# A change to a kernel

A Trainium2 kernel in raw Bass. Each change is traced through the code before it is run; then its result is given, and at the end why.

## The inputs

From the reference program:

~~~python
D_MODEL = 1024
BATCH = 1
SEQ = 256
DEPTH = 1
GRID_W = 64
CTX_LEN = 256
RMS_EPS = 1e-6
SHORT_CONV = 3
D_HYENA = 512
HYENA_ORDER = 2
HYENA_EMB_BANDS = 16
HYENA_EMB_DIM = 1 + 2 * HYENA_EMB_BANDS
HYENA_FILTER_HIDDEN = 64
HYENA_DECAY_TARGET = 1e-2
HYENA_MIN_DECAY = math.log(HYENA_DECAY_TARGET) / 1.5
HYENA_MAX_DECAY = math.log(HYENA_DECAY_TARGET) / 0.3
MLSTM_HEADS = 4
MLSTM_HEAD_DIM = 128
D_MLSTM = MLSTM_HEADS * MLSTM_HEAD_DIM
MLSTM_CHUNK = 128
N_BRANCHES = 2
HY_COLS = (HYENA_ORDER + 1) * D_HYENA
ML_COLS = 4 * D_MLSTM
GATE_COLS = 4 * MLSTM_HEADS
MERGE_COLS = N_BRANCHES * D_MODEL
ML_START = HY_COLS
GATE_START = ML_START + ML_COLS
MERGE_START = GATE_START + GATE_COLS
D_IN_PROJ = MERGE_START + MERGE_COLS
N_EXPERTS = 16
EC_CAPACITY_FACTOR = 2
D_FF_EXPERT = 2 * D_MODEL
DEPTH_2 = 2
N_HEADS = 8
N_KV_HEADS = 2
HEAD_DIM = 64
GQA_GROUP = N_HEADS // N_KV_HEADS
ATTN_WIDTH = N_HEADS * HEAD_DIM
KV_WIDTH = N_KV_HEADS * HEAD_DIM
WINDOW = 128
def setup_inputs(seed=0):
    out = dict(first_inputs(seed))
    for name, value in second_inputs(seed + 1).items():
        if name != "x":
            out[name + "_2"] = value
    return out
def setup_inputs(seed=0):
    import zlib
    import numpy as np
    out = dict(_drawn_inputs(seed))
    spreads = {}
    factors = {'b_ada': 2.824,
     'norm_mix_g': 7.892,
     'norm_ffn_g': 39.789,
     'hy_f_b1': 8.0,
     'hy_f_b2': 6.321,
     'ml_norm_g': 200.0,
     'b_gate_2': 8.0,
     'attn_sink_2': 27.794,
     'ctx': 8.0,
     'c_ctx': 8.0,
     'b_in': 4.137,
     'ml_conv': 8.0}
    for name, (base, spread) in spreads.items():
        noise = np.random.default_rng([zlib.crc32(name.encode()), seed]).standard_normal(out[name].shape)
        drawn = base * np.exp(spread * noise) if base else spread * noise
        out[name] = __import__('jax').numpy.asarray(drawn.astype(out[name].dtype))
    for name, factor in factors.items():
        out[name] = (out[name] * factor).astype(out[name].dtype)
    return out
~~~

## The kernel

This version passes the check below. Parts that the changes do not touch are left out, as marked.

~~~python
from contextlib import ExitStack
import numpy as np
import concourse.bass as bass
from concourse import mybir
from concourse.alu_op_type import AluOpType as ALU
F32 = mybir.dt.float32
F32R = mybir.dt.float32r
U32 = mybir.dt.uint32
ACT = mybir.ActivationFunctionType
X = mybir.AxisListType.X
P = 128
D = 1024
KD = D // P
T = 256
TT = T // P
ROW = 64
HYC = 512
ORDERS = 2
HID = 64
# ... lines 20 to 24 left out
DFE = 2 * D
# ... lines 26 to 61 left out
COLS, N_COLS = offsets(("c", 16), ("g_mix", 8), ("g_ffn", 8), ("b_hy", 12), ("b_q", 4), ("b_k", 4), ("b_o", 4),
# ... lines 63 to 66 left out
FILT, N_FILT = offsets(("z", T), ("w1", HID), ("w2", 2 * HID), ("w3", 4 * HYC), ("decay", TT * HYC))
TABS, N_TABS = offsets(("dft", 2 * TT * T), ("idft", 2 * TT * T), ("causal", 2 * 384))
# ... lines 69 to 93 left out
def build(nc, d):
    with ExitStack() as ctx:
        def sb(name, shape, dt=F32):
            return ctx.enter_context(nc.sbuf_tensor(name, shape, dt))
        signals = {}
        def sig(name):
            if name not in signals:
                signals[name] = ctx.enter_context(nc.semaphore(name))
            return signals[name]
        with nc.sbuf_tensor("ring_lo", [P, RING, SLOT], F32R) as ring_lo:
            pass
        ring = sb("ring", [P, RING, SLOT])
        cols = sb("cols", [P, N_COLS])
        lcols = sb("lcols", [P, N_LCOLS])
        const = sb("const", [P, 2 * P + T])
        ident, ones, iota = const[:, 0:P], const[:, P:2 * P], const[:, 2 * P:]
        x_tok = sb("x_tok", [P, TT, D])
        area_n = sb("area_n", [P, 4096])
        area_h = sb("area_h", [P, 4096])
        ada_rows = sb("ada_rows", [P, 3, 512])
# ... lines 114 to 117 left out
        silu_c = sb("silu_c", [P, KD, 32])
        wgate = sb("wgate", [P, KD, 16])
# ... lines 120 to 122 left out
        fin_rows = sb("fin_rows", [P, D])
        with ExitStack() as first:
            def early(name, n, dt=F32):
                return first.enter_context(nc.sbuf_tensor(name, [P, n], dt))
            tables = early("tables", N_TABS)
            spectra = early("spectra", ORDERS * 2 * TT * HYC)
            hy_a = early("hy_a", 8 * T)
# ... lines 130 to 132 left out
        with nc.sbuf_tensor("ring_b", [P, RING, SLOT], F32) as ring_b:
            pass
        with nc.sbuf_tensor("w_hi", [P, SPLITS, SLOT], F32R) as w_hi:
# ... lines 136 to 139 left out
        with nc.sbuf_tensor("hid_area", [P, 8 * T], F32) as hid_area:
# ... lines 141 to 143 left out
        with nc.sbuf_tensor("att_r", [P, 4096], F32R) as att_r:
            pass
        att_area = sb("att_area", [P, 4096])
        with nc.sbuf_tensor("scan_area", [P, 4368], F32) as scan_area:
            pass
        tabs2 = sb("tabs2", [P, N_TABS2])
        with nc.sbuf_tensor("expert_area", [P, 2560], F32) as expert_area:
            pass
        mixer_area = sb("mixer_area", [P, 2560])
        ps = ctx.enter_context(nc.psum_tensor("ps", [P, 8, 512], F32))
        def bank(i):
            return ps[:, i, :]
        def col(name, i=0, n=1, rows=P):
            return cols[0:rows, COLS[name] + i:COLS[name] + i + n]
# ... lines 158 to 160 left out
        cn = area_n[:, 2048:].rearrange("p (t d) -> p t d", t=TT)
# ... lines 162 to 172 left out
        r = Region(tables, 0, N_TABS)
# ... lines 174 to 186 left out
        filt = tail[:, 0:N_FILT]
        r = Region(tail, 0, 2 * TT * H * VW)
        v_tok = r.take(2 * TT, H, VW)
        z_tok = tail[:, 0:TT * HYC].rearrange("p (t c) -> p t c", t=TT)
        raw_at = r.at
        raw = tail[:, raw_at:raw_at + 2048].rearrange("p (c t) -> p c t", c=4)
        yt = tail[:, raw_at:raw_at + 2048].rearrange("p (c t) -> p c t", c=4)
        r = Region(tail, raw_at, raw_at + 2048)
        ee = r.take(2, TT, T)
        inter = r.take(TT, 2 * VW)
        den = r.take(TT, 2)
        hsq = tail[:, raw_at:raw_at + 1024].rearrange("p (h e) -> p h e", h=TT * H)
        r = Region(scan_area, 0, 4368)
        hy_b = r.take(4, T)
        oT = r.take(H, T)
        mrow = r.take(2, T)
        zrow = r.take(T)
        kw = r.take(TT, 2, P)
        states = r.take(2 * H, VW)
        def hy(c):
            return hy_a[:, c * T:(c + 1) * T] if c < 8 else hy_b[:, c - 8, :]
        wg_wide = scan_area[:, 2816:3840].rearrange("p (k g h) -> p k g h", k=KD, g=4)
        r = Region(lcols, 0, N_LCOLS)
        gcols = r.take(4, 2, TT, H)
        mcols = r.take(8)
        hstat = stat[:, 0:2, :].rearrange("p a b -> p (a b)")
        gtmp = area_h[:, 2048:4096].rearrange("p (t d) -> p t d", t=TT)
        sq1 = hy_a[:, 0:D]
        half_dft = hy_a[:, D:D + 2 * TT * P].rearrange("p (j t c) -> p j t c", j=2, t=TT)
        h2T = area_h[:, 0:2048].rearrange("p (k t) -> p k t", k=KD)
        r = Region(area_h, 0, 2048)
        bdiag = r.take(NE, CAP)
        scat = r.take(T)
        r = Region(area_h, 2048, 4096)
        sel = r.take(TT, NE * CAP)
        aff = r.take(TT, NE)
        esum = r.take(TT)
        affT = r.take(T)
        topv = r.take(NE * 2)
        topf = r.take(NE * 2)
        rep = r.take(2, 4, CAP)
        igcols = r.take(2, NE)
        xe = r.take(KD, CAP)
        grow2 = area_n[:, 3072:4096]
        gtmp2 = xn
        zeros = expert_area[:, 0:512]
        grow = expert_area[:, 1024:1024 + D]
        r = Region(expert_area, 0, 2560)
        sa = r.take(512)
        hid_e = r.take(512)
        hTe = r.take(4, P)
        ye = r.take(D)
        sq = expert_area[:, 0:D]
        norm_row = area_n[:, 2048:3072]
        r = Region(area_n, 3072, 4096)
        sa2 = r.take(2, T)
        hid = r.take(2, T)
        r = Region(hid_area, 0, 8 * T)
        qk = r.take(TT, 10, 64)
        rtmp = r.take(4, TT, 80)
        pooledT = hid_area[:, 0:4 * T].rearrange("p (g t) -> p g t", g=4)
        r = Region(mixer_area, 0, 2560)
        p_tok = r.take(TT, 512)
        q2T = r.take(4, T)
        k2T = r.take(T)
        v2 = vbias[:, 0:TT * P].rearrange("p (t e) -> p t e", t=TT)
        mst = r.take(TT, 4, 8)
        sgate = area_h[:, :].rearrange("p (k g t) -> p k g t", k=KD, g=2)
        att = att_area[:, :].rearrange("p (t h k) -> p t h k", t=TT, h=8)
        r = Region(att_r, 0, 4096)
        mixT = r.take(2, 4, T)
        a2T = r.take(2, 4, T)
        mT = (u_hi, u_lo)
        def upper_part(n):
            return att_r[:, 0:SLOT] if n in ALONE else w_hi[:, PLACE[n] % SPLITS, :]
        attT = area_n[:, :].rearrange("p (k h q) -> p k h q", k=TT, h=8)
        rope = tabs2[:, 0:32].rearrange("p (f t c) -> p f t c", f=2, t=TT)
        amask = tabs2[:, TABS2["amask"]:TABS2["pool"]].rearrange("p (t k) -> p t k", t=TT)
        poolm = tabs2[:, TABS2["pool"]:].rearrange("p (g s t) -> p g s t", g=4, s=TT)
        pool_w = lcols[:, LCOLS["pool_w"]:].rearrange("p (g e) -> p g e", g=4)
# ... lines 267 to 273 stand in the diff
                sp.dma_start(half[:, s:s + 2, :].rearrange("p s n -> p (s n)"),
                             d["stream"][n]).then_inc(sig(f"pair_loaded{pair}"), 16)
            for i in range(PAIRS):
                load(i, i)
            with sp.Fori(1, FIRST_SLOTS // RING) as rev:
                for i in range(PAIRS):
                    sp.wait_ge(sig("slot_used"), rev * RING + (2 * i + 2 - RING))
                    load(i, rev * PAIRS + i)
            sp.wait_ge(sig("z_done"), ORDERS)
            def load_four(q, n):
                half = (ring_b, ring)[q // 2]
                s = q % 2 * 4
                sp.dma_start(half[:, s:s + 4, :].rearrange("p s n -> p (s n)"),
                             d["experts"][n]).then_inc(sig(f"quad_loaded{q}"), 16)
            for q in range(QUADS):
                if q >= 2:
                    sp.wait_ge(sig("slot_used"), FIRST_SLOTS - RING + 4 * (q - 2) + 4)
                load_four(q, q)
            with sp.Fori(1, NE * EXPERT_SLOTS // (2 * RING)) as rev:
                for q in range(QUADS):
                    sp.wait_ge(sig("slot_used"), rev * (2 * RING) + (FIRST_SLOTS - 2 * RING + 4 * q + 4))
                    load_four(q, rev * QUADS + q)
            with sp.Fori(0, LAYERS * LAYER_SLOTS // RING) as rev:
                for i in range(PAIRS):
                    sp.wait_ge(sig("slot_used"), rev * RING + (LAYERS_AT - RING + 2 * i + 2))
                    load(i, rev * PAIRS + (FIRST_SLOTS // 2 + i))
            for t in range(TT):
                sp.wait_ge(sig("out_ready"), t + 1)
                sp.dma_start(d["out"][:, t, :], x_tok[:, t, :]).then_inc(sig("stored"), 16)
            sp.wait_ge(sig("stored"), TT * 16)
# ... lines 304 to 322 stand in the diff
                    A.activation(stat[:, 2, 0:1], col("eps"), ACT.Sqrt)
                for t in range(TT):
                    if source is not None:
                        act.wait_ge(source, before + t + 1)
                    step(A.activation(scratch, src[:, t, :], ACT.Square, accum_out=stat[:, at, t:t + 1]))
                    A.activation(stat[:, at, 2 + t:3 + t], stat[:, at, t:t + 1], ACT.Sqrt, scale=1.0 / D,
                                 bias=col("eps")).then_inc(ready, 1)
            act.wait_ge(sig("filt_loaded"), 32)
            A.activation(silu_c[:, :, 0:2], cols[:, 0:16].rearrange("p (k s) -> p k s", s=2),
                         ACT.Silu).then_inc(sig("silu_ready"), 1)
            for n, h in enumerate((hid1, hid2)):
                act.wait_ge(sig("arg_ready"), n + 1)
                rows = (n + 1) * HID
                A.activation(h[0:rows, :], arg[0:rows, :], ACT.Sin).then_inc(sig("hid_ready"), 1)
            act.wait_ge(sig("filt_out_loaded"), 32)
            w3_minus = filt[HID:2 * HID, FILT["w3"] + 2 * HYC:FILT["decay"]]
            A.activation(w3_minus, w3_minus, ACT.Copy, scale=-1.0).then_inc(sig("hid_ready"), 1)
            act.wait_ge(sig("x_loaded"), 16)
            root_mean_square(step, x_tok, sq1, 0, sig("rms_ready"))
            act.wait_ge(sig("ctx_loaded"), 16)
            act.wait_ge(sig("rms_ready"), TT)
            root_mean_square(step, cn, sq1, 1, sig("rms_ready"))
            for o in range(ORDERS):
                act.wait_ge(sig("spec_ready"), o + 1)
# ... lines 347 to 352 stand in the diff
            act.wait_ge(sig("mod1_ready"), 1)
            for k in range(0, KD, 2):
                act.wait_ge(sig("hT_ps"), KD - 1)
                for s in range(2):
                    last = A.activation(hT[:, k, s * T:(s + 1) * T], ps[:, k, s * T:(s + 1) * T], ACT.Identity,
                                        scale=mod1[:, s, k:k + 1], bias=ada_cols[:, s, k:k + 1])
                last.then_inc(sig("hT_ready_a"), 1)
            def unit_ready(n):
                act.wait_ge(sig("unit_ready"), n + 1)
                return bank(n % 4 if n < 31 else 34 - n if n < 33 else 6 + n % 2)
            def to_conv(n, c, bias, width):
                b = unit_ready(n)
                if c >= 4:
                    act.wait_ge(sig("conv_done"), c - 3)
                A.activation(raw[:, c % 4, 0:width], b[:, 0:width], ACT.Identity,
                             bias=bias).then_inc(sig("unit_kept"), 1)
            b = unit_ready(0)
            for g in range(4):
                last = A.copy(gates[0:H, g, :], b[32 * g:32 * g + H, :])
            last.then_inc(sig("unit_kept"), 1)
            for h in range(H):
                to_conv(1 + h, h, col("b_k", h), 2 * T)
            act.wait_ge(sig("gates_biased"), 1)
            step(A.activation(lnb[0:H, :, :], g_forget[0:H], ACT.Abs))
            step(A.activation(lnb[0:H, :, :], lnb[0:H, :, :], ACT.Exp, scale=-1.0))
            A.activation(lnb[0:H, :, :], lnb[0:H, :, :], ACT.Ln,
                         bias=col("one", rows=H)).then_inc(sig("softplus_ready"), 1)
            for h in range(H):
                to_conv(5 + h, 4 + h, col("b_q", h), T)
            act.wait_ge(sig("gate_rows"), 1)
            act.wait_ge(sig("softplus_ready"), 1)
            A.activation(g_in[0:H, :, T:], g_in[0:H, :, T:], ACT.Exp)
            A.activation(lnb[0:H, :, :], lnb[0:H, :, :], ACT.Exp, scale=-1.0).then_inc(sig("softplus_ready"), 1)
            for h in range(H):
                act.wait_ge(sig("conv_done"), h + 1)
                A.activation(kT[:, h, :], kT[:, h, :], ACT.Silu).then_inc(sig("k_ready"), 1)
            for h in range(H):
                act.wait_ge(sig("conv_done"), 4 + h + 1)
                A.activation(qT[:, h, :], qT[:, h, :], ACT.Silu).then_inc(sig("q_ready"), 1)
            for h in range(H):
                b = unit_ready(9 + h)
                A.activation(oT[:, h, :], b[:, 0:T], ACT.Sigmoid, bias=col("b_o", h)).then_inc(sig("unit_kept"), 1)
            for c in range(12):
                to_conv(13 + c, 8 + c, col("b_hy", c), T)
            act.wait_ge(sig("gcols_ps"), 1)
            def merge_gates(*units):
                for n in units:
                    b, m = unit_ready(n), n - 25
                    A.activation(merge[:, m // 2, m % 2, :], b[:, 0:T], ACT.Sigmoid,
                                 bias=col("b_merge", m)).then_inc(sig("unit_kept"), 1)
            merge_gates(*range(25, 31))
            for h in range(H):
                act.wait_ge(sig("state_ps"), h + 1)
                A.copy(states[:, 2 * h:2 * h + 2, :],
                       bank(6)[:, 0:2 * VW].rearrange("p (s e) -> p s e", s=2)).then_inc(sig("state_kept"), 1)
            for h in range(H):
                act.wait_ge(sig("gaps_ready"), h + 1)
                A.activation(ee, ee, ACT.Exp, scale=-1.0).then_inc(sig("decay_ready"), 1)
                act.wait_ge(sig("inter_ps"), h + 1)
                if h >= 1:
                    act.wait_ge(sig("head_done"), h)
                for t in range(TT):
                    for s in range(2):
                        last = A.activation(inter[:, t, s * VW:(s + 1) * VW], bank(t)[:, s * VW:(s + 1) * VW],
                                            ACT.Copy, scale=gcols[:, 1, s, t, h:h + 1])
                last.then_inc(sig("inter_kept"), 1)
            merge_gates(31, 32)
            for o in range(ORDERS):
                act.wait_ge(sig("z_ps"), o + 1)
                if o >= 1:
                    act.wait_ge(sig("signal_ps"), o)
                A.copy(z_tok, ps[:, 4:6, :]).then_inc(sig("z_kept"), 1)
                if o == 0:
                    act.wait_ge(sig("hsum_ready"), 1)
                    A.activation(hstat, hstat, ACT.Sqrt, scale=1.0 / P, bias=col("eps")).then_inc(sig("hrms_ready"), 1)
                    merge_gates(33, 34, 35, 36)
                else:
                    merge_gates(37, 38, 39, 40)
            act.wait_ge(sig("grow_ps"), 1)
            A.copy(grow, ps[:, 4:6, :].rearrange("p b n -> p (b n)")).then_inc(sig("grow_ready"), 1)
            A.activation(stat[:, 2, 0:1], col("eps"), ACT.Sqrt)
            for t in range(TT):
                act.wait_ge(sig("x1_ready"), t + 1)
                step(A.activation(xn[:, t, :], x_tok[:, t, :], ACT.Square, accum_out=stat[:, 0, t:t + 1]))
                A.activation(stat[:, 0, 2 + t:3 + t], stat[:, 0, t:t + 1], ACT.Sqrt, scale=1.0 / D,
# ... lines 438 to 481 left out
            root_mean_square(step, x_tok, sq, 0, sig("rms_ready"), sig("x2_ready"))
            for l in range(LAYERS):
                def square(n, t):
# ... lines 485 to 488 left out
                    step(A.activation(xn[:, t, :], x_tok[:, t, :], ACT.Square, accum_out=stat[:, 0, t:t + 1]))
                    A.activation(stat[:, 0, 2 + t:3 + t], stat[:, 0, t:t + 1], ACT.Sqrt, scale=1.0 / D,
# ... lines 491 to 611 left out
            root_mean_square(step, x_tok, xn[:, 0, :], 0, sig("rms_ready"), sig("h_ready"), LAYERS * 3 * TT)
        @block.vector
        def _(dve):
            V = nc.vector
            step = Link(dve, sig("dve_step"))
            V.memset(silu_c[:, :, :], 0.0).then_inc(sig("cleared"), 1)
            V.memset(ada_rows[:, :, :], 0.0).then_inc(sig("cleared"), 1)
            V.memset(wg_wide, 0.0).then_inc(sig("cleared"), 1)
# ... lines 620 to 639 left out
            dve.wait_ge(sig("filt_loaded"), 32)
# ... lines 641 to 643 left out
            dve.wait_ge(sig("filt_out_loaded"), 32)
            dve.wait_ge(sig("cleared"), 3)
            V.tensor_copy(wg_wide[:, :, :, 0:H],
                          wgate[:, :, :].rearrange("p k (g h) -> p k g h", g=4)).then_inc(sig("cleared"), 1)
            decay = filt[:, FILT["decay"]:].rearrange("p (t c) -> p t c", t=TT)
            dve.wait_ge(sig("filt_out_loaded"), 32)
# ... lines 650 to 666 left out
            dve.wait_ge(sig("x_loaded"), 16)
            normalize(step, sig("rms_ready"), 0, 0, x_tok, xn, sig("norm_ready"))
            butterflies(0)
            dve.wait_ge(sig("ctx_loaded"), 16)
            normalize(step, sig("rms_ready"), TT, 1, cn, cn, sig("norm_ready"))
            butterflies(1)
            def ada_row(r, b):
                dve.wait_ge(sig("ada_ps"), r + 1)
                V.tensor_tensor(ada_rows[:, r, :], bank(b), ada_rows[:, r, :], ALU.add).then_inc(sig("ada_row"), 1)
# ... lines 676 to 682 left out
            dve.wait_ge(sig("ada_bias_loaded"), 64)
# ... lines 684 to 698 left out
            V.tensor_tensor(gates[0:H], gates[0:H], cols[0:H, COLS["b_gate"]:COLS["b_gate"] + 4].unsqueeze(2)
# ... lines 700 to 769 left out
            dve.wait_ge(sig("tabs_loaded"), 16)
# ... lines 771 to 851 left out
            def first_sum(t):
                dve.wait_ge(sig("mixed1_ps"), t + 1)
                step(V.tensor_tensor(gtmp[:, t, :], two_banks(4 + 2 * t), grow, ALU.mult))
                V.tensor_tensor(x_tok[:, t, :], x_tok[:, t, :], gtmp[:, t, :], ALU.add).then_inc(sig("x1_ready"), 1)
            def second_norm(t):
                dve.wait_ge(sig("rms_ready"), 2 * TT + t + 1)
                step(V.reciprocal(stat[:, 0, t:t + 1], stat[:, 0, 2 + t:3 + t]))
                V.tensor_scalar(xn[:, t, :], x_tok[:, t, :], stat[:, 0, t:t + 1], None,
# ... lines 860 to 932 left out
            for t in range(TT):
                dve.wait_ge(sig("moe_ps"), t + 1)
                step(V.tensor_tensor(gtmp2[:, t, :], two_banks(2 * t), grow2, ALU.mult))
                V.tensor_tensor(x_tok[:, t, :], x_tok[:, t, :], gtmp2[:, t, :], ALU.add).then_inc(sig("x2_ready"), 1)
            def final_norm(before, done):
                for t in range(TT):
                    dve.wait_ge(sig("rms_ready"), before + t + 1)
                    step(V.reciprocal(stat[:, 0, t:t + 1], stat[:, 0, 2 + t:3 + t]))
                    V.scalar_tensor_tensor(x_tok[:, t, :], x_tok[:, t, :], stat[:, 0, t:t + 1], fin_rows[:, :],
# ... lines 942 to 944 left out
            for l in range(LAYERS):
                def norm(n, t):
# ... lines 947 to 950 left out
                    V.scalar_tensor_tensor(xn[:, t, :], x_tok[:, t, :], stat[:, 0, t:t + 1], norm_row,
# ... lines 952 to 957 left out
                def add_ffn(done, t):
                    dve.wait_ge(sig("down_step"), done * DOWN_STEPS - 1 + t)
                    V.scalar_tensor_tensor(x_tok[:, t, :], two_banks(2 * t), 0.5, x_tok[:, t, :],
                                           ALU.mult, ALU.add).then_inc(sig("h_ready"), 1)
                def add_mixer(done, t):
                    dve.wait_ge(sig("mixer_ps"), (done - 1) * TT + t + 1)
                    V.tensor_tensor(x_tok[:, t, :], two_banks(2 * t), x_tok[:, t, :],
# ... lines 965 to 1112 left out
        def _(pe):
# ... lines 1114 to 1145 left out
            def ada_turn(r, b):
                pe.wait_ge(sig("const_loaded"), 16)
                pe.wait_ge(sig("ada_row"), r + 1)
                for q in range(4):
                    turn(bank(b)[:, q * P:(q + 1) * P], ada_rows[:, r, q * P:(q + 1) * P],
                         ready=sig("ada_T_ps") if q == 3 else None)
            pe.wait_ge(sig("filt_loaded"), 32)
            f = {k: filt[:, v:] for k, v in FILT.items()}
# ... lines 1154 to 1156 left out
            pe.wait_ge(sig("filt_out_loaded"), 32)
            pe.wait_ge(sig("hid_ready"), 2)
            for o in range(ORDERS):
                for side in range(2):
                    if side == 1:
                        pe.wait_ge(sig("hid_ready"), 3)
                    for t in range(TT):
                        mm(bank((2 + 4 * o + 2 * side + t) % 8), hid2[:, t * P:(t + 1) * P],
                           f["w3"][:, (2 * side + o) * HYC:(2 * side + o + 1) * HYC], ready=sig("filter_ps"))
# ... lines 1166 to 1172 left out
            def turned_in(*ks):
                for k in ks:
                    for t in range(2 * TT):
                        src = (xn if t < TT else cn)[:, t % TT, k * P:(k + 1) * P]
                        turn(bank(k)[:, t * P:(t + 1) * P], src, ready=sig("hT_ps") if t == 3 else None)
            pe.wait_ge(sig("half_loaded"), 16)
# ... lines 1179 to 1185 left out
            pe.wait_ge(sig("const_loaded"), 16)
# ... lines 1187 to 1199 left out
            pe.wait_ge(sig("cleared"), 4)
# ... lines 1201 to 1299 left out
            pe.wait_ge(sig("tabs_loaded"), 16)
# ... lines 1301 to 1371 left out
            for g in range(2):
                mm(bank(4 + g), ident[:, 32 * g:32 * g + 1].broadcast_to([P, P]), ada_rows[:, 1, :],
# ... lines 1374 to 1403 left out
            for g in range(2):
                mm(bank(g), ident[:, 64 + 32 * g:65 + 32 * g].broadcast_to([P, P]), ada_rows[:, 2, :],
# ... lines 1406 to 1680 left out
def shape_tables():
# ... lines 1682 to 1695 left out
    tabs = np.concatenate([dft_t, idft_t, causal], axis=1).astype(f)
    const = np.concatenate([np.eye(P), np.ones((P, P)), np.tile(t, (P, 1))], axis=1).astype(f)
# ... lines 1698 to 1720 left out
    return tabs, half_t, const, z, decay, tabs2, tokens
def lay_out(a):
# ... lines 1723 to 1736 left out
    tabs, half_t, const, z, decay, tabs2, tokens = shape_tables()
# ... lines 1738 to 1758 left out
    for l in range(LAYERS):
# ... lines 1760 to 1766 left out
        wba = a["w_branch_attn_2"][l].reshape(2, 4, 64, D).transpose(1, 0, 2, 3).reshape(512, D)
# ... lines 1768 to 1781 left out
    out["cols"] = np.concatenate([
# ... lines 1783 to 1789 left out
    assert out["cols"].shape == (P, N_COLS)
# ... lines 1791 to 1796 left out
    out["filt"] = np.concatenate([on_rows(z.T), on_rows(a["hy_f_w1"][0]), on_rows(np.tile(a["hy_f_w2"][0], (1, 2)))],
                                 axis=1)
    w3 = a["hy_f_w3"][0].reshape(HID, ORDERS, 2, HYC).transpose(2, 0, 1, 3).reshape(2 * HID, ORDERS * HYC)
    out["filt_out"] = np.concatenate([w3, w3, decay], axis=1)
    out["tabs_half"] = half_t
    out["const"], out["tabs"], out["tabs2"] = const, tabs, tabs2
    out["ada_rows"] = np.repeat(a["b_ada"][0].reshape(3, 4, 512).transpose(1, 0, 2), 2, axis=0)
    out["wgate"] = w_in[:, GATE:MERGE].reshape(KD, P, 16).transpose(1, 0, 2)
# ... lines 1805 to 1807 left out
    out["x"] = a["x"][0].reshape(TT, P, D).transpose(1, 0, 2)
    out["ctx"] = a["ctx"][0].reshape(TT, P, D).transpose(1, 0, 2)
    return {k: np.ascontiguousarray(v) for k, v in out.items()}
def kernel(**inputs):
# ... lines 1812 to 1816 left out
    d["out"] = nc.dram_tensor("out_dram", (P, TT, D), F32, kind="ExternalOutput").ap()
    build(nc, d)
    r = run_bass_kernel_spmd(nc, [{f"{k}_dram": v for k, v in arrays.items()}], core_ids=[0])
    return r.results[0]["out_dram"].reshape(P, TT, D).transpose(1, 0, 2).reshape(1, T, D)
~~~

## The check

Each version is built for the chip and then run in the instruction-level simulator with its race detector on. The run must end, and the outputs must be finite and agree with the reference within bounds. A version can fail by a data race, a semaphore race, a deadlock, NaN or inf, wrong values, a read of memory that it has not written, or a refusal by the build. The simulator fills memory that was never written with NaN and refuses most reads of bytes that still belong to an earlier tile. The race detector takes semaphore waits and drains, with what follows from them, as order. Queue order serves between TensorE's matmuls and transposes, except in the row-tile case below; on another engine it does not order a compute instruction's write after an earlier compute instruction's read, whatever the distance. It also counts as data races, when nothing orders them, two engines on one PSUM bank and 32-partition quadrant, reads included; two matmuls from different row tiles of one tiling mode into one bank and quadrant; and two Pool instructions in which different Q7 cores both read or both write the same 16 partitions, the cores being counted from each operand's start partition. A wait on an engine's compute instruction covers its earlier compute instructions. Most reads of SBUF or PSUM bytes last written under another tensor's name are refused, padding included.

## Change 1, to the kernel above

~~~diff
--- before.py
+++ after.py
@@ -267,7 +267,18 @@
         block = ctx.enter_context(nc.Block())
         @block.sync
         def _(sp):
-            sp.wait_ge(sig("filt_loaded"), 32)
+            sp.dma_start(filt[:, 0:FILT["w3"]], d["filt"]).then_inc(sig("filt_loaded"), 16)
+            sp.dma_start(cols[:, :], d["cols"]).then_inc(sig("filt_loaded"), 16)
+            sp.dma_start(filt[:, FILT["w3"]:], d["filt_out"]).then_inc(sig("filt_out_loaded"), 16)
+            sp.dma_start(wgate[:, :, :], d["wgate"]).then_inc(sig("filt_out_loaded"), 16)
+            sp.dma_start(hy_a[:, D:D + 2 * TT * P], d["tabs_half"]).then_inc(sig("half_loaded"), 16)
+            sp.dma_start(x_tok[:, :, :], d["x"]).then_inc(sig("x_loaded"), 16)
+            sp.dma_start(cn, d["ctx"]).then_inc(sig("ctx_loaded"), 16)
+            sp.dma_start(const[:, :], d["const"]).then_inc(sig("const_loaded"), 16)
+            sp.wait_ge(sig("cleared"), 2)
+            for g in range(4):
+                sp.dma_start(ada_rows[32 * g:32 * g + 2, :, :],
+                             d["ada_rows"][2 * g:2 * g + 2]).then_inc(sig("ada_bias_loaded"), 16)
             def load(pair, n):
                 half = (ring, ring_b)[pair // PAIRS]
                 s = pair % PAIRS * 2
@@ -304,19 +315,6 @@
         @block.scalar
         def _(act):
             A = nc.scalar
-            act.dma_start(filt[:, 0:FILT["w3"]], d["filt"]).then_inc(sig("filt_loaded"), 16)
-            act.dma_start(cols[:, :], d["cols"]).then_inc(sig("filt_loaded"), 16)
-            act.dma_start(filt[:, FILT["w3"]:], d["filt_out"]).then_inc(sig("filt_out_loaded"), 16)
-            act.dma_start(wgate[:, :, :], d["wgate"]).then_inc(sig("filt_out_loaded"), 16)
-            act.dma_start(hy_a[:, D:D + 2 * TT * P], d["tabs_half"]).then_inc(sig("half_loaded"), 16)
-            act.dma_start(x_tok[:, :, :], d["x"]).then_inc(sig("x_loaded"), 16)
-            act.dma_start(const[:, :], d["const"]).then_inc(sig("const_loaded"), 16)
-            act.dma_start(cn, d["ctx"]).then_inc(sig("ctx_loaded"), 16)
-            act.wait_ge(sig("cleared"), 2)
-            for g in range(4):
-                act.dma_start(ada_rows[32 * g:32 * g + 2, :, :],
-                              d["ada_rows"][2 * g:2 * g + 2]).then_inc(sig("ada_bias_loaded"), 16)
-            act.dma_start(tables[:, :], d["tabs"]).then_inc(sig("tabs_loaded"), 16)
             step = Link(act, sig("act_step"))
             def root_mean_square(step, src, scratch, at, ready, source=None, before=0):
                 if source is not None:
@@ -347,6 +345,7 @@
                 if o == 1:
                     act.wait_ge(sig("spec_kept"), 1)
                 A.copy(odd, ps[:, 3:6:2, :]).then_inc(sig("odd_ready"), 1)
+            act.dma_start(tables[:, :], d["tabs"]).then_inc(sig("tabs_loaded"), 16)
             act.dma_start(vbias[:, :], d["vbias"]).then_inc(sig("biases_loaded"), 16)
             act.dma_start(wrouter[:, :, :], d["wrouter"]).then_inc(sig("biases_loaded"), 16)
             act.dma_start(fin_rows[:, :], d["fin_rows"][0]).then_inc(sig("fin_loaded"), 16)
~~~

### Trace

1. The diff, in order.
 - Hunk 1 (SP): removes `sp.wait_ge(sig("filt_loaded"), 32)`. Adds loads of `filt` (two parts), `cols`, `wgate`, the half table in `hy_a`, `x_tok`, `cn` and `const`, then `sp.wait_ge(sig("cleared"), 2)` and four loads into `ada_rows`, ahead of the ring loads.
 - Hunk 2 (ACT): removes the same loads, the load of `tables`, and `act.wait_ge(sig("cleared"), 2)`.
 - Hunk 3 (ACT): issues the `tables` load after the `odd` copies, before the `vbias` load.

2. Increment totals. `filt_loaded` gets 16 + 16 = 32, and its waiters ask for 32. `filt_out_loaded` gets 32, asked 32. `half_loaded`, `x_loaded`, `ctx_loaded` and `const_loaded` get 16 each, asked 16. `ada_bias_loaded` gets 4 × 16 = 64, asked 64. `tabs_loaded` gets 16, asked 16. Each wait asks for the full total of its semaphore, so a partial completion of one DMA cannot stand in for another. The `const` and `cn` loads swap places, but they have separate semaphores. The counts agree.

3. Can SP hang at its new wait? `cleared` is raised by the first two vector instructions, `V.memset(silu_c...)` and `V.memset(ada_rows...)`. The printed vector stream has no wait before them. SP therefore reaches 2 and continues to the ring loads. The four bias loads go to `ada_rows[32*g : 32*g+2]`, that is partitions 0, 32, 64 and 96 with one neighbour each. They start after the memset of `ada_rows`, because one engine's second increment covers its first two instructions. That write-after-write is ordered.

4. Does losing SP's `filt_loaded` wait expose the ring? `load(i, i)` writes `ring`, a tensor held in the outer stack and separate from `tail`, `cols` and the other early destinations. The first trips i = 0, 1, up to PAIRS − 1 write fresh slots. Later trips still have `slot_used` waits, for instance `rev * RING + (2 * i + 2 - RING)`, which is 2 at rev = 1, i = 0. The removed wait only delayed the start. DMAs issued from one queue may finish out of order, as the Trainium skill says under DMA, but the destinations are disjoint and each wait counted in step 2 asks for the full total of its semaphore.

5. Does the late `tables` load starve a reader? The printed waits on `tabs_loaded` are one on PE near line 1300 and one on the vector engine near line 770. PE's earlier transform work stands beside `pe.wait_ge(sig("half_loaded"), 16)`, the separate half table. ACT reaches the load after two trips, o = 0 and o = 1, of `spec_ready` and `odd_ready`. No printed producer of `spec_ready` waits on `tabs_loaded` first. Part of those streams is left out, as is the placement of `odd`, so neither can be closed further from the page.

6. The removed ACT block takes one wait with it: `act.wait_ge(sig("cleared"), 2)`. What else did it guard? Besides the `ada_rows` loads, the first compute instruction on ACT is
 `A.activation(silu_c[:, :, 0:2], cols[:, 0:16]..., ACT.Silu)`.
 The vector engine writes the same bytes in `V.memset(silu_c[:, :, :], 0.0)`. The tensor is [P, 8, 32], and the memset covers all 256 elements per partition; ACT writes columns 0 and 1 of each of the 8 groups, 16 elements, all inside the memset. The two writes overlap, and the memset must come first for the result to be right.

7. Which waits now stand before that activation? Hunk 2 and the printed kernel together show the head of the ACT stream complete: `A = nc.scalar`, `step = Link(...)`, the definition of `root_mean_square`, which issues nothing until called, and then `act.wait_ge(sig("filt_loaded"), 32)`. That is the only wait before the activation.

8. Could `filt_loaded` carry the order indirectly? Its two increments come from the first two SP DMAs, the `filt` and `cols` loads. SP issues both before `sp.wait_ge(sig("cleared"), 2)`, with no wait in front of them. SP's wait on `cleared` comes later and can order only what SP issues after it. Nothing in the chain from those DMAs to ACT passes through the vector engine.

9. Does the vector side wait for ACT before the memset? It is the first instruction of its block, after `step = Link(dve, ...)`, so no order runs the other way either. The Trainium skill's architecture page says the engines run in parallel and meet only through semaphores. In practice the memset likely ends long before two DMAs land, so the values would probably be right; the race detector takes waits as order, not time.

10. Other ACT writes after the removed wait. `A.activation(h[0:rows, :], arg...)` follows `arg_ready`, and the `w3` negation follows `filt_out_loaded`. `sq1` is `hy_a[:, 0:1024]`, while the half table is at 1024 to 1535, so they do not meet. The vector engine keeps `dve.wait_ge(sig("cleared"), 3)` before it fills `wg_wide`. Only `silu_c` is exposed.

11. Weighing. The semaphore totals hold, SP is not blocked, and the ring loads are independent. One fault remains: vector memset and ACT Silu write the same columns of `silu_c` with no wait between them on any schedule, at the very start of the run. The forecast is that the race detector reports a data race on `silu_c`, before any consequence of the delayed `tables` load could matter.

Verdict before the run: it fails with a data race (chance of passing: 4 in 100).

### Result

The version failed with a data race.

~~~text
RaceCondition: Single-core race (core 0)
WRITE(silu_c) without proper synchronization with prior op WRITE(silu_c) which is DVE instruction #1, but this WRITE is only synchronized with DVE instructions through #0.
Prior Instruction I-1555 : DVE Memset out=[dt.float32@silu_c_set:[[256, 128], [1, 256]]] mode=Const constant=0  update:S[cleared]++1
Current Instruction I-231 : ACT Activation wait:S[filt_loaded]>=32 out=[dt.float32@silu_c_set:[[256, 128], [32, 8], [1, 2]]] in=[dt.float32@cols_set:[[154, 128], [1, 16]], 0, 1, 0] func=ActivationFunctionType.Silu  update:S[silu_ready]++1
~~~

## Trying a fix

Steps 6 to 8 found this fault. DVE instruction #1, the `silu_c` memset raising `cleared` (I-1555), races with ACT's Silu write (I-231), whose `filt_loaded` >= 32 covers DVE only through #0. Restoring `cleared` >= 2 on ACT supplies the order; the loads moved to SP stay there.

~~~diff
--- before.py
+++ after.py
@@ -327,4 +327,5 @@
                                  bias=col("eps")).then_inc(ready, 1)
             act.wait_ge(sig("filt_loaded"), 32)
+            act.wait_ge(sig("cleared"), 2)
             A.activation(silu_c[:, :, 0:2], cols[:, 0:16].rearrange("p (k s) -> p k s", s=2),
                          ACT.Silu).then_inc(sig("silu_ready"), 1)
~~~

The new wait puts both opening memsets before the Silu write. It cannot hang, since neither printed memset waits on ACT, and the later `cleared` increments follow the counted ones on the same engine. The remaining risk is a fault the first one hid: the late `tables` load or the earlier ring loads may meet left-out lines. The printed waits show no such conflict, so a pass is likely. Chance of passing: 88 in 100.

The patched version passed the check.

The run confirms that the restored wait removes the race and that no other fault follows in this check; the patched version was not run on a chip. The patch cures the race but orders slightly more than needed: Silu needs only the first `cleared` increment, and 2 also holds it behind the `ada_rows` memset. It keeps on SP every load that the change moved there.

## Why change 1 failed

The check takes waits, not elapsed time, as order. In the passing kernel `act.wait_ge(sig("cleared"), 2)`, needed for the `ada_rows` loads, stood ahead of the Silu activation on the same queue and ordered it too; it protected `silu_c` as a side effect.

The Trainium skill's architecture page calls unsynced concurrent access to the same memory a real hazard. A memset landing last would zero the Silu columns.

The trace in hindsight. The forecast was right. Steps 6 to 8 decided it: the removed wait, the overlapping writes, and a `filt_loaded` that carries nothing from the vector engine.

Step 5 left the late `tables` load open because lines are left out. The patched version keeps that move and SP's ring loads without the `filt_loaded` wait, so its pass settles both for this check, though neither was tested alone. Step 9's remark that the memset likely ends first is a guess about timing, which no run measured. The trace named no second fault, and none appeared.

To carry over. When a wait leaves a queue, as here with the DMA loads it stood before, list every later instruction on that queue that the wait also ordered, reads and writes alike, such as compute writes over a buffer another engine clears. Then check whether any wait that remains before such an instruction counts an increment that is ordered after the other engine's access.
